# A change to a kernel

A Trainium2 kernel in Tile for eight cores. Each change is traced through the code before it is run; then its result is given, and at the end why.

## The inputs

From the reference program:

~~~python
D_MODEL = 1024
BATCH = 1
SEQ = 512
DEPTH = 1
N_META = 16
A_HEADS = 4
A_DK = 64
A_DV = 2 * A_DK
B_HEADS = 4
B_DQ = 128
B_DC = 256
B_DV = 128
IDX_HEADS = 8
IDX_DIM = 64
IDX_TOPK_MAX = 256
REL_BUCKETS = 32
REL_MAX_DIST = 128
N_BIAS_HEADS = A_HEADS + B_HEADS
D_FF = 2816
Q_BLOCK = 128
EPS = 1e-6
A_SCALE = A_DK ** -0.5
B_SCALE = B_DC ** -0.5
IN_SIZES = (
    A_HEADS * 2 * A_DK,
    A_HEADS * 2 * A_DK,
    A_HEADS * A_DV,
    B_HEADS * B_DQ,
    B_DC,
    IDX_HEADS * IDX_DIM,
    IDX_DIM,
    IDX_HEADS,
)
N_IN = sum(IN_SIZES)
IN_SPLITS = [int(v) for v in np.cumsum(IN_SIZES)[:-1]]
D_MIX = A_HEADS * A_DV + B_HEADS * B_DV
kernel_name = 'hymba_diffattn_dsa_macaron'
_drawn_inputs = setup_float32
def setup_float32(seed: int = 0) -> dict:
    key = jax.random.key(0)
    ks = jax.random.split(key, 32)
    f32 = jnp.float32
    def nrm(k, shape, scale):
        return jax.random.normal(k, shape, f32) * scale
    def gain(k, shape):
        return 1.0 + 0.02 * jax.random.normal(k, shape, f32)
    L = DEPTH
    return {
        'x': nrm(ks[0], (BATCH, SEQ, D_MODEL), 1.0),
        'meta_tokens': nrm(ks[1], (N_META, D_MODEL), 1.0),
        'rel_bias': nrm(ks[2], (REL_BUCKETS, N_BIAS_HEADS), 0.1),
        'ffn1_norm': gain(ks[3], (L, D_MODEL)),
        'ffn1_w_gate': nrm(ks[4], (L, D_MODEL, D_FF), D_MODEL ** -0.5),
        'ffn1_w_up': nrm(ks[5], (L, D_MODEL, D_FF), D_MODEL ** -0.5),
        'ffn1_w_down': nrm(ks[6], (L, D_FF, D_MODEL), D_FF ** -0.5),
        'mix_norm': gain(ks[7], (L, D_MODEL)),
        'w_in': nrm(ks[8], (L, D_MODEL, N_IN), D_MODEL ** -0.5),
        'a_q_norm': gain(ks[9], (L, A_DK)),
        'a_k_norm': gain(ks[10], (L, A_DK)),
        'a_lambda_q1': nrm(ks[11], (L, A_DK), 0.1),
        'a_lambda_k1': nrm(ks[12], (L, A_DK), 0.1),
        'a_lambda_q2': nrm(ks[13], (L, A_DK), 0.1),
        'a_lambda_k2': nrm(ks[14], (L, A_DK), 0.1),
        'a_subln': gain(ks[15], (L, A_DV)),
        'b_kv_norm': gain(ks[16], (L, B_DC)),
        'b_w_uk': nrm(ks[17], (L, B_HEADS, B_DQ, B_DC), B_DQ ** -0.5),
        'b_q_norm': gain(ks[18], (L, B_DC)),
        'b_w_uv': nrm(ks[19], (L, B_HEADS, B_DC, B_DV), B_DC ** -0.5),
        'w_out': nrm(ks[20], (L, D_MIX, D_MODEL), D_MIX ** -0.5),
        'ffn2_norm': gain(ks[21], (L, D_MODEL)),
        'ffn2_w_gate': nrm(ks[22], (L, D_MODEL, D_FF), D_MODEL ** -0.5),
        'ffn2_w_up': nrm(ks[23], (L, D_MODEL, D_FF), D_MODEL ** -0.5),
        'ffn2_w_down': nrm(ks[24], (L, D_FF, D_MODEL), D_FF ** -0.5),
    }
def setup_float32(seed=0):
    import zlib
    import numpy as np
    out = dict(_drawn_inputs(seed))
    spreads = {}
    factors = {'ffn1_norm': 4.708,
     'mix_norm': 2.72,
     'a_q_norm': 5.233,
     'a_k_norm': 5.195,
     'a_lambda_k2': 3.114,
     'a_subln': 36.935,
     'b_kv_norm': 8.0,
     'b_q_norm': 8.0,
     'ffn2_norm': 22.063,
     'rel_bias': 5.934,
     'a_lambda_k1': 2.895}
    for name, (base, spread) in spreads.items():
        noise = np.random.default_rng([zlib.crc32(name.encode()), seed]).standard_normal(out[name].shape)
        drawn = base * np.exp(spread * noise) if base else spread * noise
        out[name] = __import__('jax').numpy.asarray(drawn.astype(out[name].dtype))
    for name, factor in factors.items():
        out[name] = (out[name] * factor).astype(out[name].dtype)
    return out
def setup_inputs():
    return {k: jnp.asarray(v).astype(jnp.bfloat16) for k, v in setup_float32(0).items()}
~~~

## The kernel

This version passes the check below. Parts that the changes do not touch are left out, as marked.

~~~python
import math
import ml_dtypes
import numpy as np
import concourse.bass as bass
from concourse import mybir
BF = mybir.dt.bfloat16
FH = mybir.dt.float16
F32 = mybir.dt.float32
ALU = mybir.AluOpType
ACTF = mybir.ActivationFunctionType
AX = mybir.AxisListType
CORES = ("core_a", "core_b", "hbm")
GROUPS = [list(range(8))]
NEG = -1e30
EPS = 1e-6
W = 1056
# ... lines 17 to 26 left out
def _bucket_table():
    m = np.arange(W)
    n = 527 - m
    nn = np.maximum(n, 0)
    nf = np.maximum(nn, 1).astype(np.float32)
    large = 16 + (np.log(nf / np.float32(16)) / np.float32(math.log(8.0)) * np.float32(16)).astype(np.int32)
    b = np.where(nn < 16, nn, np.minimum(large, 31))
    oh = np.zeros((33, W), np.float32)
    oh[b, m] = 1.0
    oh[:, n < 0] = 0.0
    oh[32, n < 0] = 1.0
    return oh
def _const_tables():
    i128 = np.eye(128, dtype=np.float32)
    i64 = np.eye(64, dtype=np.float32)
    anti = np.ascontiguousarray(i64[::-1])
    stack = np.concatenate([i64, i64], 0)
    dup = np.concatenate([stack, stack], 1)
# ... lines 45 to 51 stand in the diff
        inc = cc.remote_dma_broadcast_einops(out, src, remote_sem=recv, **pattern)
        cc.wait_inc(recv, inc, acquire=[out])
        return cc.last_trigger
def _allgather(tc, out, src):
    return _send(tc, out, src, repeat="R p f -> S p R f")
def _alltoall(tc, out, src):
    return _send(tc, out, src, rearrange="R P S F -> S P R F")
def _after(tc, ins, dep):
    tc.add_manual_dep(ins.ins, dep.ins.name,
                      mybir.DependencyInfo(mybir.DependencyClass.Sync, mybir.DependencyReason.DATA), reason="order")
def kernel(tc, ins, outs):
# ... lines 63 to 65 left out
    with ExitStack() as es:
        wp = es.enter_context(tc.sbuf_pool(name="wp", bufs=1))
        sp = es.enter_context(tc.sbuf_pool(name="sp", bufs=2))
        pp = es.enter_context(tc.psum_pool(name="pp", bufs=1))
        def b1(name):
            return pp.tile([128, 512], F32, name=name, tag="b1", bufs=4)
        def b2(name):
            return pp.tile([128, 1024], F32, name=name, tag="b2", bufs=2)
        def halves(t, p0, p1):
            return t[p0:p1, :].rearrange("p (u f) -> p u f", u=2)[:, :, 0:264]
        nc.scalar.preload_act_table_set("natural_log_exp_and_others")
        cbt = nc.inline_tensor(_const_tables().astype(ml_dtypes.bfloat16), "cst_tables_bf")
        cst = nc.inline_tensor(_const_tables().astype(np.float16), "cst_tables")
        oht = nc.inline_tensor(_bucket_table().astype(np.float16), "bucket_onehot")
        ones_bf = wp.tile([128, 128], BF, name="ones_bf")
        nc.vector.memset(ones_bf[:], 1.0)
        eps1 = wp.tile([128, 1], F32, name="eps1")
        nc.vector.memset(eps1[:], EPS)
        wsrc_ = wp.tile([128, 512], BF, name="wsrc_", tag="hid")
        nc.vector.memset(wsrc_[:], 1.0)
        warm = b2("warm")
        for i in range(22):
            nc.tensor.matmul(warm[:, 0:512], ones_bf[:], wsrc_[:], start=True, stop=True)
        prow = wp.tile([32, 128], BF, name="prow")
        nc.vector.memset(prow[:], 0.0)
        xT = wp.tile([128, 8, 512], BF, name="xT", tag="xT")
        nc.sync.dma_start_transpose(out=xT[:], in_=ins["x"][0, :, :])
# ... lines 93 to 102 stand in the diff
        WG = ((2304, 2888), (512, 1024), (2048, 2304), (1024, 1536), (1536, 2048), (0, 512))
        wins = {a: wp.tile([128, 8, b - a], BF, name=f"win{a}", tag=f"win{a}") for a, b in WG}
        wuk = wp.tile([128, 4, 256], BF, name="wuk")
        wuv = wp.tile([128, 4, 2, 128], BF, name="wuv")
        wo = wp.tile([128, 8, 1024], BF, name="wo")
        def load_ffn(wg, wu, wd, n, dep=None):
            ds = []
            for wt, key in ((wg, f"ffn{n}_w_gate"), (wu, f"ffn{n}_w_up")):
                src = ins[key][0, :, :].rearrange("(c p) f -> p c f", p=128)
                ds.append(nc.sync.dma_start(out=wt[:, 0:4, :], in_=src[:, 0:4, :]))
                ds.append(nc.sync.dma_start(out=wt[:, 4:8, :], in_=src[:, 4:8, :]))
            src = ins[f"ffn{n}_w_down"][0, :, :]
            ds.append(nc.sync.dma_start(out=wd[:, 0:2, :], in_=src[0:256, :].rearrange("(c p) f -> p c f", p=128)))
            ds.append(nc.sync.dma_start(out=wd[0:96, 2, :], in_=src[256:352, :]))
# ... lines 117 to 119 left out
        wsrc = ins["w_in"][0, :, :].rearrange("(c p) f -> p c f", p=128)
        def load_win(groups, dep=None):
            for a, b in groups:
                for c0 in (0, 4):
                    d = nc.sync.dma_start(out=wins[a][:, c0:c0 + 4, :], in_=wsrc[:, c0:c0 + 4, a:b])
                    if dep is not None:
                        _after(tc, d, dep)
        load_ffn(wg1, wu1, wd1, 1)
        nc.sync.dma_start(out=cfh[:], in_=cst[:, :])
        nc.gpsimd.dma_start(out=prow[8:16, :], in_=ins["mix_norm"][0, :].rearrange("(c p) -> c p", p=128))
        nc.gpsimd.dma_start(out=prow[16:24, :], in_=ins["ffn2_norm"][0, :].rearrange("(c p) -> c p", p=128))
        nc.gpsimd.dma_start(out=prow[24:26, :], in_=ins["b_q_norm"][0, :].rearrange("(c p) -> c p", p=128))
        nc.gpsimd.dma_start(out=prow[26:27, :], in_=ins["a_subln"][:, :])
# ... lines 133 to 154 stand in the diff
        pg1_ = pp.tile([128, 8, 128], BF, name="pg1_", tag="b1", bufs=4)
        nc.tensor.transpose(pg1_[:, 0, 0:8], prow[0:8, :], I_bf[0:8, 0:8])
        g1 = wp.tile([128, 8], F32, name="g1")
        nc.vector.tensor_copy(g1[:], pg1_[:, 0, 0:8])
        pmt = pp.tile([128, 8, 128], BF, name="pmt", tag="b1", bufs=4)
        for c in range(8):
            nc.tensor.transpose(pmt[:, c, 0:16], mrow[:, c * 128:(c + 1) * 128], I_bf[0:16, 0:16])
# ... lines 162 to 168 stand in the diff
        sqm = wp.tile([128, 8, 16], BF, name="sqm")
        nc.vector.tensor_mul(sqm[:], mT[:], mT[:])
        gx = wp.tile([128, 8, 8, 66], FH, name="gx", tag="gx")
        nc.vector.tensor_tensor(gx[:, :, :, 64:66], mT[:].rearrange("p c (s t) -> p c s t", s=8),
                                g1[:].unsqueeze(2).unsqueeze(3).to_broadcast([128, 8, 8, 2]), op=ALU.mult)
        for c in range(8):
            nc.vector.tensor_scalar(gx[:, c, :, 0:64], xT[:, c, :].rearrange("p (s t) -> p s t", s=8),
                                    g1[:, c:c + 1], None, op0=ALU.mult)
        sqt = [wp.tile([128, 4, 512], BF, name=f"sqt{i}", tag=f"y1s{i}") for i in range(2)]
        for c in range(8):
            sq = sqt[c // 4][:, c % 4, :]
            if c in (0, 2, 4, 5, 7):
                nc.scalar.activation(sq, xT[:, c, :], ACTF.Square)
            else:
                nc.vector.tensor_mul(sq, xT[:, c, :], xT[:, c, :])
        ps_rs = b2("ps_rs")
# ... lines 185 to 187 left out
        def token_rs():
            for c in range(8):
                nc.tensor.matmul(ps_rs[:, 0:512], ones_bf[:], sqt[c // 4][:, c % 4, :], start=(c == 0), stop=(c == 7))
                nc.tensor.matmul(ps_rs[:, 512:528], ones_bf[:], sqm[:, c, :], start=(c == 0), stop=(c == 7))
            nc.scalar.activation(rsl[:], ps_rs[:, 0:528], ACTF.Ln, scale=1.0 / 1024, bias=eps1[:])
            nc.scalar.activation(rs1[:, :, 0:64], rsl[:, 0:512].rearrange("p (s t) -> p s t", s=8), ACTF.Exp, scale=-0.5)
            nc.scalar.activation(rs1[:, :, 64:66], rsl[:, 512:528].rearrange("p (s t) -> p s t", s=8), ACTF.Exp, scale=-0.5)
# ... lines 195 to 198 left out
        for u in range(2):
            for ib, (h0, hn) in enumerate(HB):
                sl = slice(u * 264, (u + 1) * 264)
                pg = b1("pg")
                for c in range(8):
                    nc.tensor.matmul(pg[0:hn, 0:264], wg1[:, c, h0:h0 + hn], gxf[:, c, sl], start=(c == 0), stop=(c == 7))
                pu = b1("pu")
                for c in range(8):
                    nc.tensor.matmul(pu[0:hn, 0:264], wu1[:, c, h0:h0 + hn], gxf[:, c, sl], start=(c == 0), stop=(c == 7))
                gt = sp.tile([128, 264], F32, name="gt")
                nc.vector.tensor_mul(gt[0:hn, :], pg[0:hn, 0:264], rs1f[0:hn, sl])
                st = sp.tile([128, 264], F32, name="st")
                last_silu = nc.scalar.activation(st[0:hn, :], gt[0:hn, :], ACTF.Silu)
                last_hid = nc.vector.tensor_mul(hid1[0:hn, ib, sl], pu[0:hn, 0:264], st[0:hn, :])
        with tc.issue_after(last_silu.ins):
            nc.scalar.preload_act_table_set("natural_log_exp_and_others")
        pgr = pp.tile([128, 8, 128], BF, name="pgr", tag="b1", bufs=4)
        nc.tensor.transpose(pgr[:, 0, 0:32], prow[:], I_bf[0:32, 0:32])
        gall = wp.tile([128, 32], F32, name="gall")
        nc.scalar.copy(gall[:], pgr[:, 0, 0:32])
        g2 = gall[:, 8:16]
        g3 = gall[:, 16:24]
        gbq = gall[:, 24:26]
# ... lines 222 to 237 stand in the diff
            send = wp.tile([128, 8, 4, 66], FH, name=f"y1s{q}", tag=f"y1s{q}")
            for cc in range(4):
                c = q * 4 + cc
                pd = b2("pd")
                for u in range(2):
                    for ib, (h0, hn) in enumerate(HB):
                        nc.tensor.matmul(pd[:, u * 512:u * 512 + 264], wd1[0:hn, ib, c * 128:(c + 1) * 128],
                                         hid1[0:hn, ib, u * 264:(u + 1) * 264], start=(ib == 0), stop=(ib == 2))
                for u in range(2):
                    src = pd[:, u * 512:u * 512 + 264].rearrange("p (s t) -> p s t", s=4)
                    dst = send[:, u * 4:(u + 1) * 4, cc, :]
                    if u == 0:
                        nc.scalar.copy(dst, src)
                    else:
                        nc.vector.tensor_copy(dst, src)
# ... lines 253 to 259 stand in the diff
        for q in range(2):
# ... lines 261 to 300 stand in the diff
                             start=True, stop=True)
        cmask = wp.tile([64, 528], F32, name="cmask", tag="rs1")
        nc.scalar.copy(cmask[:].rearrange("p (u f) -> p u f", u=2), halves(pm, 0, 64))
        with tc.issue_after(last_hid.ins):
            lp = wp.tile([128, 2, 64], F32, name="lp")
            nc.vector.tensor_mul(lp[:], lams[:, 0:4:2, :], lams[:, 1:4:2, :])
            ls = wp.tile([128, 2], F32, name="ls")
            nc.vector.tensor_reduce(ls[:], lp[:], axis=AX.X, op=ALU.add)
            le = wp.tile([128, 2], F32, name="le")
            nc.scalar.activation(le[:], ls[:], ACTF.Exp)
            sgn = wp.tile([128, 1], F32, name="sgn")
# ... lines 312 to 378 stand in the diff
        cm = wp.tile([66, 1], F32, name="cm")
        nc.scalar.activation(cj[:], cf[:], ACTF.Square, accum_out=cm[:])
# ... lines 381 to 389 stand in the diff
        d = nc.sync.dma_start(out=wo[:], in_=ins["w_out"][0, :, :].rearrange("(c p) f -> p c f", p=128))
        _after(tc, d, trig)
        wg2 = wp.tile([128, 8, 352], BF, name="wg2", tag="wg")
        wu2 = wp.tile([128, 8, 352], BF, name="wu2", tag="wu")
# ... lines 394 to 434 stand in the diff
            pdt = b2("pdt")
            rl = sp.tile([128, 528], FH, name="rl")
            for u in range(2):
                nc.tensor.matmul(pdt[:, u * 512:u * 512 + 264], iqB[:, i, :], ikTf[:, u * 264:(u + 1) * 264], start=True, stop=True)
            if i % 2 == 0:
                nc.scalar.activation(rl[:].rearrange("p (u f) -> p u f", u=2), halves(pdt, 0, 128), ACTF.Relu)
            else:
                nc.vector.tensor_scalar(rl[:].rearrange("p (u f) -> p u f", u=2), halves(pdt, 0, 128), 0.0, None, op0=ALU.max)
            for u in range(2):
                nc.tensor.matmul(psc[0:64, u * 512:u * 512 + 264], wst[:, i, :], rl[:, u * 264:(u + 1) * 264],
                                 start=(i == 0), stop=(i == 3))
        sc = wp.tile([64, 528], F32, name="sc", tag="ms1")
        tk = wp.tile([64, 16], F32, name="tk")
        lo, hi, rng = tk[:, 0:1], tk[:, 1:2], tk[:, 2:3]
        nc.vector.tensor_reduce(lo, halves(psc, 0, 64), axis=AX.XY, op=ALU.min)
        nc.vector.tensor_tensor(sc[:].rearrange("p (u f) -> p u f", u=2), halves(psc, 0, 64),
                                cmask[:].rearrange("p (u f) -> p u f", u=2), op=ALU.add)
        nc.vector.tensor_reduce(hi, sc[:], axis=AX.X, op=ALU.max)
        steps = wp.tile([64, N_BISECT + 1], F32, name="steps")
        powc = wp.tile([64, N_BISECT + 1], F32, name="powc")
# ... lines 455 to 461 stand in the diff
        junk = wp.tile([64, 528], BF, name="junk")
        cnt = wp.tile([64, 1], F32, name="cnt")
        s1 = wp.tile([64, 1], F32, name="s1")
        for i in range(N_BISECT):
            nc.vector.tensor_scalar(junk[:], sc[:], t[:], 0.0, op0=ALU.is_ge, op1=ALU.add, accum_out=cnt[:])
            nc.vector.tensor_scalar(s1[:], cnt[:], 127.5, steps[:, i:i + 1], op0=ALU.is_ge, op1=ALU.mult)
            nc.vector.scalar_tensor_tensor(t[:], t[:], steps[:, i + 1:i + 2], s1[:], op0=ALU.subtract, op1=ALU.add)
        hit = tk[:, 3:4]
        lot = tk[:, 4:5]
        nc.vector.tensor_add(hit, t[:], steps[:, N_BISECT:N_BISECT + 1])
        nc.vector.tensor_sub(lot, t[:], steps[:, N_BISECT:N_BISECT + 1])
        nc.vector.tensor_scalar(junk[:], sc[:], hit, 0.0, op0=ALU.is_ge, op1=ALU.add, accum_out=cnt[:])
        sc2 = wp.tile([64, 528], F32, name="sc2", tag="tsb")
        nc.vector.scalar_tensor_tensor(sc2[:], junk[:], -3e38, sc[:], op0=ALU.mult, op1=ALU.add)
# ... lines 476 to 478 left out
        for i in range(8):
            nc.gpsimd.memset(io8[:, i:i + 1], float(127 - i))
        eq = wp.tile([64, 8], F32, name="eq")
        nc.vector.tensor_scalar(eq[:], io8[:], cnt[:], None, op0=ALU.is_equal)
        pick, anyp, thr = tk[:, 5:6], tk[:, 6:7], tk[:, 7:8]
        nc.vector.tensor_reduce(anyp, eq[:], axis=AX.X, op=ALU.add)
        nc.vector.tensor_mul(eq[:], eq[:], m8[:])
        nc.vector.tensor_reduce(pick, eq[:], axis=AX.X, op=ALU.add)
        nc.vector.tensor_scalar(anyp, anyp, -1.0, 1.0, op0=ALU.mult, op1=ALU.add)
# ... lines 488 to 493 stand in the diff
            nc.vector.tensor_reduce(nm[:], halves(pl, 0, 128), axis=AX.XY, op=ALU.max, negate=True)
            P = sp.tile([128, 528], FH, name="P")
            l = sp.tile([128, 1], F32, name="l")
            nc.scalar.activation(P[:].rearrange("p (u f) -> p u f", u=2), halves(pl, 0, 128), ACTF.Exp, bias=nm[:], accum_out=l[:])
            r = sp.tile([128, 1], F32, name="r")
            nc.vector.reciprocal(r[:], l[:])
            if scale2 is not None:
                D = sp.tile([128, 64], FH, name="D64")
                nc.vector.tensor_scalar(D[:], stackI_fh, r[:], scale2, op0=ALU.mult, op1=ALU.mult)
            else:
                D = sp.tile([128, 128], FH, name="D128")
                nc.vector.tensor_scalar(D[:], I_fh, r[:], None, op0=ALU.mult)
            return P, D
        poa = b1("poa")
        for h in range(4):
            pl = b2("pl")
            b0 = (h % 2) * 64
            for u in range(2):
                o = pl[:, u * 512:u * 512 + 264]
                nc.tensor.matmul(o, qB[:, h, :], kT4[:, u * 4:(u + 1) * 4, h, :], start=True, stop=False)
                nc.tensor.matmul(o, antidup_bf[b0:b0 + 64, :], biasf[b0:b0 + 64, h // 2, u * 264:(u + 1) * 264], start=False, stop=True)
            P, D = softmax(pl, sgn[:])
            pt_ = b1("pt_")
            for r in range(8):
                nc.tensor.matmul(pt_[0:66, r * 64:(r + 1) * 64], P[:, r * 66:(r + 1) * 66], D[:], start=True, stop=True)
            PT = sp.tile([66, 512], FH, name="PT")
            nc.scalar.copy(PT[:], pt_[0:66, :])
# ... lines 521 to 524 left out
        nc.scalar.copy(oaf[:], poa[:, 0:256])
        oq = wp.tile([128, 256], BF, name="oq")
        nc.scalar.activation(oq[:], oaf[:], ACTF.Square)
        pos_ = b1("pos_")
        nc.tensor.matmul(pos_[:, 0:256], ones_bf[:], oq[:], start=True, stop=True)
        orr = wp.tile([128, 256], F32, name="orr")
        rsq(orr[:], pos_[:, 0:256], 1.0 / 128, 128)
        gs8 = wp.tile([128, 1], F32, name="gs8")
        nc.gpsimd.tensor_scalar(gs8[:], gsub, 0.8, 1.0, op0=ALU.mult, op1=ALU.mult)
        nc.vector.scalar_tensor_tensor(oT[:, 0:4, :].rearrange("p h t -> p (h t)"), oaf[:], gs8[:], orr[:], op0=ALU.mult, op1=ALU.mult)
        cT = wp.tile([128, 2, 528], FH, name="cT", tag="oh")
        for cc in range(2):
            pct = pp.tile([128, 8, 128], FH, name="pct", tag="b1", bufs=4)
# ... lines 538 to 558 stand in the diff
                    nc.tensor.matmul(pol[:, cc * 128:(cc + 1) * 128], vall[:, r, 512 + cc * 128:640 + cc * 128], PTb[:, r, :],
                                     start=(r == 0), stop=(r == 7))
            olT = sp.tile([128, 256], FH, name="olT")
            nc.vector.tensor_copy(olT[:], pol[:, 0:256])
            pob = b1("pob")
            for e in range(2):
                h = pr_ * 2 + e
                for cc in range(2):
                    nc.tensor.matmul(pob[:, e * 64:(e + 1) * 64], wuv[:, h, cc, :],
                                     olT[:, cc * 128 + e * 64:cc * 128 + (e + 1) * 64], start=(cc == 0), stop=(cc == 1))
            nc.vector.tensor_copy(oT[:, 4 + pr_ * 2:6 + pr_ * 2, :].rearrange("p h t -> p (h t)"), pob[:, 0:128])
        pw2 = b1("pwo")
# ... lines 571 to 573 left out
        h2 = wp.tile([128, 8, 64], F32, name="h2", tag="xown")
        nc.vector.tensor_add(h2[:], pw2[:].rearrange("p (c t) -> p c t", c=8), h1[:, :, 0:64])
        sq3 = wp.tile([128, 8, 64], BF, name="sq3")
        nc.scalar.activation(sq3[:], h2[:], ACTF.Square)
        pm3 = b1("pm3")
        for c in range(8):
            nc.tensor.matmul(pm3[:, 0:64], ones_bf[:], sq3[:, c, :], start=(c == 0), stop=(c == 7))
        rs3 = wp.tile([128, 64], F32, name="rs3")
        rs3_ins = rsq(rs3[:], pm3[:, 0:64], 1.0 / 1024, 128)
        h2g = wp.tile([128, 8, 64], F32, name="h2g")
        nc.vector.tensor_mul(h2g[:], h2[:], g3.unsqueeze(2).to_broadcast([128, 8, 64]))
        hn2 = wp.tile([128, 8, 64], FH, name="hn2")
        nc.vector.tensor_mul(hn2[:], h2g[:], rs3[:].unsqueeze(1).to_broadcast([128, 8, 64]))
        h2s = wp.tile([128, 8, 64], FH, name="h2s")
        nc.scalar.copy(h2s[:], h2[:])
        hall = wp.tile([128, 8, 512], FH, name="hall", tag="win512")
        last_ln = rs3_ins
        with tc.issue_after(last_ln.ins):
            nc.scalar.preload_act_table(ACTF.Silu)
# ... lines 593 to 596 left out
        hid2 = wp.tile([128, 3, 512], BF, name="hid2", tag="hid")
        for ib, (h0, hn) in enumerate(HB):
            pg = b1("pg2")
            for c in range(8):
                nc.tensor.matmul(pg[0:hn, :], wg2[:, c, h0:h0 + hn], hall4[:, :, c, :], start=(c == 0), stop=(c == 7))
            pu = b1("pu2")
            for c in range(8):
                nc.tensor.matmul(pu[0:hn, :], wu2[:, c, h0:h0 + hn], hall4[:, :, c, :], start=(c == 0), stop=(c == 7))
            st = sp.tile([128, 512], F32, name="st2", bufs=1)
            nc.scalar.activation(st[0:hn, :], pg[0:hn, :], ACTF.Silu)
            nc.vector.tensor_mul(hid2[0:hn, ib, :], pu[0:hn, :], st[0:hn, :])
        twoI = wp.tile([128, 128], FH, name="twoI")
        nc.gpsimd.tensor_scalar(twoI[:], I_fh, 2.0, 1.0, op0=ALU.mult, op1=ALU.mult)
        resf = resT[:].rearrange("p r t -> p (r t)")
        for q in range(2):
            send = wp.tile([128, 8, 2, 128], FH, name=f"y2s{q}", tag=("win2048", "bnat")[q])
            for tt in range(2):
                tb = q * 2 + tt
                pd = b2("pd2")
# ... lines 616 to 619 left out
                for u in range(2):
                    src = pd[:, u * 512:(u + 1) * 512].rearrange("p (s f) -> p s f", s=4)
                    dst = send[:, u * 4:(u + 1) * 4, tt, :]
                    if u == 0:
                        nc.scalar.copy(dst, src)
                    else:
                        nc.vector.tensor_copy(dst, src)
            recv = wp.tile([128, 8, 256], FH, name=f"y2r{q}", tag=f"y1s{q}")
            _alltoall(tc, recv[:], send[:].rearrange("p s t f -> p s (t f)"))
            pf = b1("pf")
# ... lines 630 to 633 left out
            for r in range(8):
                nc.tensor.matmul(pf[:, 0:256], I_fh, recv[:, r, :], start=False, stop=(r == 7), skip_group_check=True)
            fin = wp.tile([128, 256], BF, name=f"fin{q}")
            nc.scalar.mul(fin[:], pf[:, 0:256], 0.5)
            fall = wp.tile([128, 8, 256], BF, name=f"fall{q}", tag=f"y1r{q}")
# ... lines 639 to 643 left out
~~~

## The check

Each version is built for the chip and then run in the instruction-level simulator with its race detector on. The run must end, and the outputs must be finite and agree with the reference within bounds. A version can fail by a data race, a semaphore race, a deadlock, NaN or inf, wrong values, a read of memory that it has not written, or a refusal by the build. The simulator fills memory that was never written with NaN and refuses most reads of bytes that still belong to an earlier tile. Tile gives a tile its slot at its first write; tiles of one tag take their slots in the order in which the code first writes them, while other ready work may be reordered; a deadlock over slots is found when the kernel is built.

## Change 1, to the kernel above

~~~diff
--- before.py
+++ after.py
@@ -45,7 +45,8 @@
     antidup = np.concatenate([np.concatenate([anti, anti], 1)] * 2, 0)
     z = np.zeros((64, 64), np.float32)
     antibd = np.concatenate([np.concatenate([anti, z], 1), np.concatenate([z, anti], 1)], 0)
-    return np.concatenate([i128, stack, dup, antidup, antibd], 1)
+    bd = np.kron(np.eye(2, dtype=np.float32), np.ones((64, 64), np.float32))
+    return np.concatenate([i128, stack, dup, antidup, antibd, bd], 1)
 def _send(tc, out, src, **pattern):
     with tc.collective(replica_groups=GROUPS, shared_outs=[out], sems=1) as cc:
         (recv,) = cc.sems
@@ -93,10 +94,15 @@
         nc.scalar.dma_start(out=prow[0:8, :], in_=ins["ffn1_norm"][0, :].rearrange("(c p) -> c p", p=128))
         mrow = wp.tile([16, 1024], BF, name="mrow")
         nc.scalar.dma_start(out=mrow[:], in_=ins["meta_tokens"][:, :])
-        CW = 128 + 64 + 128 + 128 + 128
+        CW = 128 + 64 + 128 + 128 + 128 + 128
         cfh = wp.tile([128, CW], FH, name="cfh")
         cbf = wp.tile([128, CW], BF, name="cbf")
         nc.scalar.dma_start(out=cbf[:], in_=cbt[:, :])
+        relT = wp.tile([33, 8], BF, name="relT")
+        nc.vector.memset(relT[:], NEG)
+        nc.scalar.dma_start(out=relT[0:32, :], in_=ins["rel_bias"][:, :])
+        oh = wp.tile([33, W], FH, name="oh", tag="oh")
+        nc.scalar.dma_start(out=oh[:], in_=oht[:, :])
         wg1 = wp.tile([128, 8, 352], BF, name="wg1", tag="wg")
         wu1 = wp.tile([128, 8, 352], BF, name="wu1", tag="wu")
         wd1 = wp.tile([128, 3, 1024], BF, name="wd1", tag="wd")
@@ -133,22 +139,16 @@
         for i, key in enumerate(("a_q_norm", "a_k_norm")):
             nc.gpsimd.dma_start(out=prow[27 + i:28 + i, 0:64], in_=ins[key][:, :])
             nc.gpsimd.dma_start(out=prow[27 + i:28 + i, 64:128], in_=ins[key][:, :])
-        relT = wp.tile([33, 8], BF, name="relT")
-        nc.vector.memset(relT[:], NEG)
-        nc.gpsimd.dma_start(out=relT[0:32, :], in_=ins["rel_bias"][:, :])
         lams = wp.tile([128, 4, 64], BF, name="lams")
         for i, key in enumerate(("a_lambda_q1", "a_lambda_k1", "a_lambda_q2", "a_lambda_k2")):
             nc.gpsimd.dma_start(out=lams[:, i, :], in_=ins[key][0:1, :].to_broadcast([128, 64]))
         gkv = wp.tile([66, 256], BF, name="gkv")
         nc.gpsimd.dma_start(out=gkv[:], in_=ins["b_kv_norm"][0:1, :].to_broadcast([66, 256]))
-        oh = wp.tile([33, W], FH, name="oh", tag="oh")
-        nc.sync.dma_start(out=oh[:], in_=oht[:, :])
-        load_win(WG[0:3])
-        cf32 = wp.tile([64, 128], F32, name="cf32")
-        nc.gpsimd.tensor_copy(cf32[:], cfh[0:64, 192:320])
+        load_win(WG[0:5])
         I_fh = cfh[:, 0:128]
         I_bf = cbf[:, 0:128]
         stackI_fh = cfh[:, 128:192]
+        bdones_fh = cfh[:, 576:704]
         dupI_bf = cbf[:, 192:320]
         antidup_bf = cbf[:, 320:448]
         antibd_bf = cbf[:, 448:576]
@@ -162,7 +162,7 @@
         mT = wp.tile([128, 8, 16], BF, name="mT")
         nc.vector.tensor_copy(mT[:], pmt[:, :, 0:16])
         pid_v = nc.vector.partition_id()
-        pid_s = nc.sync.partition_id()
+        pid_g = nc.gpsimd.partition_id()
         def rsq(dst, src, scale, n):
             nc.scalar.activation(dst, src, ACTF.Ln, scale=scale, bias=eps1[0:n, :])
             return nc.scalar.activation(dst, dst, ACTF.Exp, scale=-0.5)
@@ -222,16 +222,42 @@
         gsub = gall[:, 26:27]
         gaq = gall[:, 27:28]
         gak = gall[:, 28:29]
+        gaq8 = wp.tile([128, 1], F32, name="gaq8")
+        nc.gpsimd.tensor_scalar(gaq8[:], gaq, 0.125, 1.0, op0=ALU.mult, op1=ALU.mult)
+        tbl = nc.dram_tensor("bias_tbl", [8, W], BF)
+        tsb = wp.tile([8, W], BF, name="tsb", tag="tsb")
+        pt = b2("ptab")
+        for u in range(2):
+            nc.tensor.matmul(pt[0:8, u * 512:u * 512 + 512], relT[:], oh[:, u * 512:(u + 1) * 512], start=True, stop=True)
+        nc.vector.tensor_copy(tsb[:, 0:1024], pt[0:8, :])
+        pt2 = b1("ptab2")
+        nc.tensor.matmul(pt2[0:8, 0:W - 1024], relT[:], oh[:, 1024:W], start=True, stop=True)
+        nc.vector.tensor_copy(tsb[:, 1024:W], pt2[0:8, 0:W - 1024])
+        nc.gpsimd.dma_start(out=tbl[:, :], in_=tsb[:])
+        bnat = wp.tile([128, 4, 528], BF, name="bnat", tag="bnat")
+        for h in range(8):
+            src = bass.AP(tbl, pid_g * (-64) + (448 + h * W), [[1, 64], [1, 528]])
+            nc.gpsimd.dma_start(out=bnat[(h % 2) * 64:(h % 2) * 64 + 64, h // 2, :], in_=src)
+        bias = wp.tile([128, 4, 8, 66], BF, name="bias")
+        for pr_ in range(4):
+            nc.gpsimd.tensor_copy(bias[:, pr_, :, 0:64], bnat[:, pr_, 16:528].rearrange("p (r t) -> p r t", r=8))
+            nc.gpsimd.tensor_copy(bias[:, pr_, :, 64:66], bnat[:, pr_, 0:16].rearrange("p (r t) -> p r t", r=8))
+        biasf = bias[:].rearrange("p a r t -> p a (r t)")
+        mrev = wp.tile([64, 528], BF, name="mrev")
+        nc.gpsimd.tensor_scalar(mrev[:], biasf[0:64, 0, :], -1e29, NEG, op0=ALU.is_lt, op1=ALU.mult)
         idn = I_fh
         xown = wp.tile([128, 8, 66], F32, name="xown", tag="xown")
         nc.vector.tensor_copy(xown[:, :, 0:64], xT[:, :, bass.ds(pid_v * 64, 64)])
         nc.vector.tensor_copy(xown[:, :, 64:66], mT[:, :, bass.ds(pid_v * 2, 2)])
         rsown = wp.tile([128, 66], F32, name="rsown")
         nc.vector.tensor_scalar(rsown[:], rs1f[:, bass.ds(pid_v * 66, 66)], 0.5, None, op0=ALU.mult)
+        rsg = wp.tile([128, 8, 66], F32, name="rsg")
+        xg = wp.tile([128, 8, 66], F32, name="xg")
+        g2b = g2.unsqueeze(2).to_broadcast([128, 8, 66])
+        nc.gpsimd.tensor_mul(xg[:], xown[:], g2b)
+        nc.gpsimd.tensor_mul(rsg[:], g2b, rsown[:].unsqueeze(1).to_broadcast([128, 8, 66]))
         h1 = wp.tile([128, 8, 66], F32, name="h1")
         hg = wp.tile([128, 8, 66], FH, name="hg")
-        hgl = wp.tile([128, 8, 66], FH, name="hgl")
-        hgf = wp.tile([128, 4, 66], F32, name="hgf")
         sq2 = wp.tile([128, 8, 66], BF, name="sq2")
         recvs = []
         for q in range(2):
@@ -253,7 +279,7 @@
             recv = wp.tile([128, 8, 264], FH, name=f"y1r{q}", tag=f"y1r{q}")
             trig = _alltoall(tc, recv[:], send[:].rearrange("p s c t -> p s (c t)"))
             recvs.append(recv)
-        load_win(WG[3:], trig)
+        load_win(WG[5:], trig)
         for d in (nc.sync.dma_start(out=wuk[:], in_=ins["b_w_uk"][0].rearrange("h d c -> d h c")),
                   nc.sync.dma_start(out=wuv[:], in_=ins["b_w_uv"][0].rearrange("h (u c) d -> c h u d", u=2))):
             _after(tc, d, trig)
@@ -261,40 +287,24 @@
             pr = b1("pr")
             for r in range(8):
                 nc.tensor.matmul(pr[:, 0:264], idn, recvs[q][:, r, :], start=(r == 0), stop=(r == 7))
-            hs = h1[:, q * 4:(q + 1) * 4, :]
-            nc.vector.tensor_mul(hs, pr[:, 0:264].rearrange("p (c t) -> p c t", c=4),
-                                 rsown[:].unsqueeze(1).to_broadcast([128, 4, 66]))
-            nc.vector.tensor_add(hs, hs, xown[:, q * 4:(q + 1) * 4, :])
-            nc.vector.tensor_mul(hgf[:], hs, g2[:, q * 4:(q + 1) * 4].unsqueeze(2).to_broadcast([128, 4, 66]))
-            nc.vector.tensor_copy(hg[:, q * 4:(q + 1) * 4, :], hgf[:])
-            nc.vector.tensor_sub(hgl[:, q * 4:(q + 1) * 4, :], hgf[:], hg[:, q * 4:(q + 1) * 4, :])
-            nc.scalar.activation(sq2[:, q * 4:(q + 1) * 4, :], hs, ACTF.Square)
-        pms = b1("pms")
-        for c in range(8):
-            nc.tensor.matmul(pms[0:66, 0:1], sq2[:, c, :], ones_bf[:, 0:1], start=(c == 0), stop=(c == 7))
+            qs = slice(q * 4, (q + 1) * 4)
+            prv = pr[:, 0:264].rearrange("p (c t) -> p c t", c=4)
+            hgf = sp.tile([128, 4, 66], F32, name="hgf", bufs=1)
+            nc.vector.tensor_mul(hgf[:], prv, rsg[:, qs, :])
+            nc.vector.tensor_add(hg[:, qs, :], hgf[:], xg[:, qs, :])
+            nc.vector.tensor_mul(h1[:, qs, :], prv, rsown[:].unsqueeze(1).to_broadcast([128, 4, 66]))
+            nc.vector.tensor_add(h1[:, qs, :], h1[:, qs, :], xown[:, qs, :])
+            nc.scalar.activation(sq2[:, qs, :], h1[:, qs, :], ACTF.Square)
+        def token_norm():
+            pms = b1("pms")
+            for c in range(8):
+                nc.tensor.matmul(pms[0:66, 128:129], sq2[:, c, :], ones_bf[:, 0:1], start=(c == 0), stop=(c == 7))
+            for c in range(8):
+                nc.tensor.matmul(pms[:, 0:66], ones_bf[:], sq2[:, c, :], start=(c == 0), stop=(c == 7))
+            rsq(rs2b[:], pms[:, 0:66], 1.0 / 1024, 128)
+            rsq(rs2[:], pms[0:66, 128:129], 1.0 / 1024, 66)
+        rs2b = wp.tile([128, 66], F32, name="rs2b")
         rs2 = wp.tile([66, 1], F32, name="rs2")
-        rsq(rs2[:], pms[0:66, 0:1], 1.0 / 1024, 66)
-        tbl = nc.dram_tensor("bias_tbl", [8, W], BF)
-        tsb = wp.tile([8, W], BF, name="tsb", tag="tsb")
-        pt = b2("ptab")
-        for u in range(2):
-            nc.tensor.matmul(pt[0:8, u * 512:u * 512 + 512], relT[:], oh[:, u * 512:(u + 1) * 512], start=True, stop=True)
-        nc.scalar.copy(tsb[:, 0:1024], pt[0:8, :])
-        pt2 = b1("ptab2")
-        nc.tensor.matmul(pt2[0:8, 0:W - 1024], relT[:], oh[:, 1024:W], start=True, stop=True)
-        nc.scalar.copy(tsb[:, 1024:W], pt2[0:8, 0:W - 1024])
-        nc.sync.dma_start(out=tbl[:, :], in_=tsb[:])
-        bnat = wp.tile([128, 4, 528], BF, name="bnat", tag="bnat")
-        for h in range(8):
-            src = bass.AP(tbl, pid_s * (-64) + (448 + h * W), [[1, 64], [1, 528]])
-            nc.sync.dma_start(out=bnat[(h % 2) * 64:(h % 2) * 64 + 64, h // 2, :], in_=src)
-        bias = wp.tile([128, 4, 8, 66], BF, name="bias")
-        for pr_ in range(4):
-            nc.gpsimd.tensor_copy(bias[:, pr_, :, 0:64], bnat[:, pr_, 16:528].rearrange("p (r t) -> p r t", r=8))
-            nc.gpsimd.tensor_copy(bias[:, pr_, :, 64:66], bnat[:, pr_, 0:16].rearrange("p (r t) -> p r t", r=8))
-        biasf = bias[:].rearrange("p a r t -> p a (r t)")
-        mrev = wp.tile([64, 528], BF, name="mrev")
-        nc.gpsimd.tensor_scalar(mrev[:], biasf[0:64, 0, :], -1e29, NEG, op0=ALU.is_lt, op1=ALU.mult)
         pm = b2("pmask")
         for u in range(2):
             nc.tensor.matmul(pm[0:64, u * 512:u * 512 + 264], antidup_bf[0:64, 0:64], mrev[:, u * 264:(u + 1) * 264],
@@ -312,67 +322,63 @@
             nc.vector.tensor_sub(sgn[:], le[:, 1:2], le[:, 0:1])
             nc.vector.tensor_scalar(sgn[:], sgn[:], -0.2, None, op0=ALU.add)
             nc.vector.memset(sgn[0:64, :], 1.0)
-        def proj(a, b, name, fine=False):
+        def wcols(a, c, n):
+            base = max(k for k in wins if k <= a)
+            return wins[base][:, c, a - base:a - base + n]
+        def proj_nat(a, b, name):
             p = b1(name)
-            base = max(k for k in wins if k <= a)
             for c in range(8):
-                nc.tensor.matmul(p[0:66, 0:b - a], hg[:, c, :], wins[base][:, c, a - base:b - base],
-                                 start=(c == 0), stop=(c == 7 and not fine))
-            if fine:
+                nc.tensor.matmul(p[0:66, 0:b - a], hg[:, c, :], wcols(a, c, b - a), start=(c == 0), stop=(c == 7))
+            return p
+        def proj_t(a, n, name):
+            p = b1(name)
+            for i in range(4):
                 for c in range(8):
-                    nc.tensor.matmul(p[0:66, 0:b - a], hgl[:, c, :], wins[base][:, c, a - base:b - base], start=False, stop=(c == 7))
+                    nc.tensor.matmul(p[:, i * n:(i + 1) * n], wcols(a + i * 128, c, 128), hg[:, c, 0:n], start=(c == 0), stop=(c == 7))
             return p
-        p1 = proj(2816, 2888, "pj1", True)
-        ik2 = wp.tile([66, 2, 64], FH, name="ik2")
-        nc.vector.tensor_scalar(ik2[:], p1[0:66, 0:64].unsqueeze(1).to_broadcast([66, 2, 64]), rs2[:], None, op0=ALU.mult)
-        iw = wp.tile([64, 8], F32, name="iw")
-        nc.vector.tensor_scalar(iw[:], p1[0:64, 64:72], rs2[0:64, :], 0.125 * 8 ** -0.5, op0=ALU.mult, op1=ALU.mult)
-        pik = pp.tile([128, 8, 128], FH, name="pik", tag="b1", bufs=4)
-        nc.tensor.transpose(pik[:, 0, 0:66], ik2[:].rearrange("p a f -> p (a f)"), I_fh[0:66, 0:66])
+        p1 = b1("pj1")
+        for c in range(8):
+            nc.tensor.matmul(p1[:, 0:66], wcols(2816, c, 64).unsqueeze(1).to_broadcast([128, 2, 64]), hg[:, c, :], start=(c == 0), stop=(c == 7))
+        for c in range(8):
+            nc.tensor.matmul(p1[:, 128:136], hg[:, c, 0:64].unsqueeze(1).to_broadcast([128, 2, 64]), wcols(2880, c, 8), start=(c == 0), stop=(c == 7))
+        token_norm()
         iks = wp.tile([128, 66], FH, name="iks")
-        nc.vector.tensor_copy(iks[:], pik[:, 0, 0:66])
+        nc.vector.tensor_mul(iks[:], p1[:, 0:66], rs2b[:])
         ikT = wp.tile([128, 8, 66], FH, name="ikT")
         _allgather(tc, ikT[:], iks[:])
-        p2 = proj(2304, 2816, "pj2", True)
-        iqs = wp.tile([64, 512], FH, name="iqs")
-        nc.scalar.mul(iqs[:], p2[0:64, :], rs2[0:64, :])
-        piq = pp.tile([128, 8, 128], FH, name="piq", tag="b1", bufs=4)
-        for i in range(4):
-            nc.tensor.transpose(piq[:, i, 0:64], iqs[:, i * 128:(i + 1) * 128], I_fh[0:64, 0:64])
-        iqB = wp.tile([128, 4, 128], FH, name="iqB")
-        nc.gpsimd.memset(iqB[:], 0.0)
-        nc.vector.tensor_copy(iqB[0:64, :, 0:64], piq[0:64, 0:4, 0:64])
-        nc.vector.tensor_copy(iqB[64:128, :, 64:128], piq[64:128, 0:4, 0:64])
-        pw = b1("pw")
-        nc.tensor.matmul(pw[:, 0:8], cf32[:], iw[:], start=True, stop=True)
         wst = wp.tile([128, 4, 64], FH, name="wst")
         for hf in range(2):
             r0 = hf * 64
             wv = wp.tile([128, 8], F32, name=f"wv{hf}")
-            nc.vector.tensor_copy(wv[r0:r0 + 64, :], pw[r0:r0 + 64, 0:8])
+            nc.vector.tensor_scalar(wv[r0:r0 + 64, :], p1[r0:r0 + 64, 128:136], 0.125 * 8 ** -0.5, None, op0=ALU.mult)
             nc.vector.tensor_mul(wst[r0:r0 + 64], stackI_fh[r0:r0 + 64, :].unsqueeze(1).to_broadcast([64, 4, 64]),
                                  wv[r0:r0 + 64, hf:8:2].unsqueeze(2).to_broadcast([64, 4, 64]))
+        iqB = wp.tile([128, 4, 128], FH, name="iqB")
+        nc.gpsimd.memset(iqB[:], 0.0)
+        p2 = proj_t(2304, 64, "pj2")
+        p2v = p2[:, 0:256].rearrange("p (i t) -> p i t", i=4)
+        rsv = rs2b[:, 0:64].unsqueeze(1).to_broadcast([128, 4, 64])
+        for hf in range(2):
+            r0 = hf * 64
+            nc.vector.tensor_mul(iqB[r0:r0 + 64, :, r0:r0 + 64], p2v[r0:r0 + 64], rsv[r0:r0 + 64])
         ksend = wp.tile([128, 4, 66], FH, name="ksend")
         vsend = wp.tile([66, 768], FH, name="vsend")
-        def group_norm(src, n, name):
-            f = wp.tile([n, 512], F32, name=name + "f", tag="gnf")
-            nc.scalar.mul(f[:], src, rs2[0:n, :])
-            s = wp.tile([n, 512], F32, name=name + "s", tag="gns")
-            nc.vector.tensor_mul(s[:], f[:], f[:])
-            m = wp.tile([n, 8], F32, name=name + "m")
-            nc.vector.tensor_reduce(m[:], s[:].rearrange("p (g d) -> p g d", g=8), axis=AX.X, op=ALU.add)
-            r = wp.tile([n, 8], F32, name=name + "r")
-            rsq(r[:], m[:], 1.0 / 64, n)
-            o = wp.tile([n, 8, 64], FH, name=name + "o")
-            nc.vector.tensor_mul(o[:], f[:].rearrange("p (g d) -> p g d", g=8), r[:].unsqueeze(2).to_broadcast([n, 8, 64]))
-            return o[:].rearrange("p g d -> p (g d)")
-        p3 = proj(512, 1024, "pj3")
-        kn = group_norm(p3[0:66, :], 66, "kn")
-        pk = pp.tile([128, 8, 128], FH, name="pk", tag="b1", bufs=4)
-        for i in range(4):
-            nc.tensor.transpose(pk[:, i, 0:66], kn[:, i * 128:(i + 1) * 128], I_fh[0:66, 0:66])
-        nc.vector.tensor_scalar(ksend[:, 0:4, :], pk[:, 0:4, 0:66], gak[:, 0:1], None, op0=ALU.mult)
-        p4 = proj(2048, 2304, "pj4")
+        def head_norm(p, n, name):
+            m = 4 * n
+            f = sp.tile([128, 4, n], F32, name=name + "f", tag="gnf", bufs=1)
+            nc.vector.tensor_mul(f[:], p[:, 0:m].rearrange("p (i t) -> p i t", i=4), rs2b[:, 0:n].unsqueeze(1).to_broadcast([128, 4, n]))
+            sq_ = sp.tile([128, 4, n], FH, name=name + "s", tag="gns", bufs=1)
+            nc.scalar.activation(sq_[:], f[:], ACTF.Square)
+            ps = b1(name + "p")
+            nc.tensor.matmul(ps[:, 0:m], bdones_fh, sq_[:].rearrange("p i t -> p (i t)"), start=True, stop=True)
+            r = sp.tile([128, 4, n], F32, name=name + "r", tag="gnr", bufs=1)
+            rsq(r[:].rearrange("p i t -> p (i t)"), ps[:, 0:m], 1.0 / 64, 128)
+            return f, r
+        p3 = proj_t(512, 66, "pj3")
+        kf, kr = head_norm(p3, 66, "kn")
+        nc.vector.scalar_tensor_tensor(ksend[:], kf[:], gak[:, 0:1], kr[:], op0=ALU.mult, op1=ALU.mult)
+        kT = wp.tile([128, 8, 264], FH, name="kT", tag="xT")
+        p4 = proj_nat(2048, 2304, "pj4")
         cf = wp.tile([66, 256], F32, name="cf")
         nc.scalar.mul(cf[:], p4[0:66, 0:256], rs2[:])
         cj = wp.tile([66, 256], F32, name="cj")
@@ -381,9 +387,8 @@
         cr = wp.tile([66, 1], F32, name="cr")
         rsq(cr[:], cm[:], 1.0 / 256, 66)
         nc.vector.scalar_tensor_tensor(vsend[:, 512:768], cf[:], cr[:], gkv[:], op0=ALU.mult, op1=ALU.mult)
-        p5 = proj(1024, 1536, "pj5")
+        p5 = proj_nat(1024, 1536, "pj5")
         nc.scalar.mul(vsend[:, 0:512], p5[0:66, :], rs2[:])
-        kT = wp.tile([128, 8, 264], FH, name="kT", tag="xT")
         _allgather(tc, kT[:], ksend[:].rearrange("p a t -> p (a t)"))
         vall = wp.tile([66, 8, 768], FH, name="vall", tag="gx")
         trig = _allgather(tc, vall[:], vsend[:])
@@ -394,41 +399,6 @@
         wd2 = wp.tile([128, 3, 1024], BF, name="wd2", tag="wd")
         load_ffn(wg2, wu2, wd2, 2, trig)
         kT4 = kT[:].rearrange("p r (a t) -> p r a t", a=4)
-        p6 = proj(1536, 2048, "pj6")
-        qbs = wp.tile([64, 512], FH, name="qbs")
-        nc.scalar.mul(qbs[:], p6[0:64, :], rs2[0:64, :])
-        pqb = pp.tile([128, 8, 128], FH, name="pqb", tag="b1", bufs=4)
-        for i in range(4):
-            nc.tensor.transpose(pqb[:, i, 0:64], qbs[:, i * 128:(i + 1) * 128], I_fh[0:64, 0:64])
-        qbT = wp.tile([128, 4, 64], FH, name="qbT")
-        nc.vector.tensor_copy(qbT[:], pqb[:, 0:4, 0:64])
-        qlT = wp.tile([128, 2, 2, 128], FH, name="qlT")
-        for pr_ in range(2):
-            pql = b1("pql")
-            for e in range(2):
-                nc.tensor.matmul(pql[e * 64:(e + 1) * 64, 0:256], qbT[:, pr_ * 2 + e, :], wuk[:, pr_ * 2 + e, :], start=True, stop=True)
-            qj = sp.tile([128, 256], F32, name="qj", bufs=1)
-            qm = sp.tile([128, 1], F32, name="qm")
-            nc.scalar.activation(qj[:], pql[:, 0:256], ACTF.Square, accum_out=qm[:])
-            qr = sp.tile([128, 1], F32, name="qr")
-            rsq(qr[:], qm[:], 1.0 / 256, 128)
-            qn = sp.tile([128, 256], FH, name="qn")
-            nc.vector.tensor_scalar(qn[:], pql[:, 0:256], qr[:], 1.0 / 16, op0=ALU.mult, op1=ALU.mult)
-            pq2 = pp.tile([128, 8, 128], FH, name="pq2", tag="b1", bufs=4)
-            for cc in range(2):
-                nc.tensor.transpose(pq2[:, cc, :], qn[:, cc * 128:(cc + 1) * 128], I_fh)
-                nc.scalar.mul(qlT[:, pr_, cc, :], pq2[:, cc, :], gbq[:, cc:cc + 1])
-        p7 = proj(0, 512, "pj7")
-        qn_ = group_norm(p7[0:64, :], 64, "qa")
-        pqa = pp.tile([128, 8, 128], FH, name="pqa", tag="b1", bufs=4)
-        for i in range(4):
-            nc.tensor.transpose(pqa[:, i, 0:64], qn_[:, i * 128:(i + 1) * 128], I_fh[0:64, 0:64])
-        qB = wp.tile([128, 4, 128], FH, name="qB")
-        nc.gpsimd.memset(qB[:], 0.0)
-        for hf in range(2):
-            r0 = hf * 64
-            nc.vector.tensor_scalar(qB[r0:r0 + 64, :, r0:r0 + 64], pqa[r0:r0 + 64, 0:4, 0:64], gaq[r0:r0 + 64, 0:1], 0.125,
-                                    op0=ALU.mult, op1=ALU.mult)
         ikTf = ikT[:].rearrange("p r t -> p (r t)")
         psc = b2("psc")
         for i in range(4):
@@ -455,7 +425,8 @@
         for i in range(N_BISECT + 1):
             nc.gpsimd.memset(powc[:, i:i + 1], 0.5 ** (i + 1))
         nc.vector.tensor_sub(rng, hi, lo)
-        nc.vector.tensor_scalar(rng, rng, 1.0001, 1e-30, op0=ALU.mult, op1=ALU.add)
+        nc.vector.tensor_scalar(rng, rng, 1.01, 1e-30, op0=ALU.mult, op1=ALU.add)
+        nc.vector.scalar_tensor_tensor(lo, rng, -1.0 / 256, lo, op0=ALU.mult, op1=ALU.add)
         nc.vector.tensor_scalar(steps[:], powc[:], rng, None, op0=ALU.mult)
         t = wp.tile([64, 1], F32, name="thr")
         nc.vector.tensor_add(t[:], lo, steps[:, 0:1])
@@ -488,6 +459,33 @@
         nc.vector.scalar_tensor_tensor(thr, anyp, lot, pick, op0=ALU.mult, op1=ALU.add)
         selm = wp.tile([64, 528], BF, name="selm")
         nc.vector.tensor_scalar(selm[:], sc[:], thr, NEG, op0=ALU.is_lt, op1=ALU.mult)
+        p7 = proj_t(0, 64, "pj7")
+        qf, qr_ = head_norm(p7, 64, "qa")
+        qB = wp.tile([128, 4, 128], FH, name="qB")
+        nc.gpsimd.memset(qB[:], 0.0)
+        for hf in range(2):
+            r0 = hf * 64
+            nc.vector.scalar_tensor_tensor(qB[r0:r0 + 64, :, r0:r0 + 64], qf[r0:r0 + 64], gaq8[r0:r0 + 64, 0:1], qr_[r0:r0 + 64],
+                                           op0=ALU.mult, op1=ALU.mult)
+        p6 = proj_t(1536, 64, "pj6")
+        qbT = wp.tile([128, 4, 64], FH, name="qbT")
+        nc.vector.tensor_mul(qbT[:], p6[:, 0:256].rearrange("p (i t) -> p i t", i=4), rs2b[:, 0:64].unsqueeze(1).to_broadcast([128, 4, 64]))
+        qlT = wp.tile([128, 2, 2, 128], FH, name="qlT")
+        for pr_ in range(2):
+            pql = b1("pql")
+            for e in range(2):
+                nc.tensor.matmul(pql[e * 64:(e + 1) * 64, 0:256], qbT[:, pr_ * 2 + e, :], wuk[:, pr_ * 2 + e, :], start=True, stop=True)
+            qj = sp.tile([128, 256], F32, name="qj", bufs=1)
+            qm = sp.tile([128, 1], F32, name="qm")
+            nc.scalar.activation(qj[:], pql[:, 0:256], ACTF.Square, accum_out=qm[:])
+            qr = sp.tile([128, 1], F32, name="qr")
+            rsq(qr[:], qm[:], 1.0 / 256, 128)
+            qn = sp.tile([128, 256], FH, name="qn")
+            nc.vector.tensor_scalar(qn[:], pql[:, 0:256], qr[:], 1.0 / 16, op0=ALU.mult, op1=ALU.mult)
+            pq2 = pp.tile([128, 8, 128], FH, name="pq2", tag="b1", bufs=4)
+            for cc in range(2):
+                nc.tensor.transpose(pq2[:, cc, :], qn[:, cc * 128:(cc + 1) * 128], I_fh)
+                nc.scalar.mul(qlT[:, pr_, cc, :], pq2[:, cc, :], gbq[:, cc:cc + 1])
         oT = wp.tile([128, 8, 64], FH, name="oT")
         def softmax(pl, scale2):
             nm = sp.tile([128, 1], F32, name="nm")
@@ -538,21 +536,29 @@
             for r in range(8):
                 nc.tensor.transpose(pct[:, r, 0:66], vall[:, r, 512 + cc * 128:640 + cc * 128], I_fh[0:66, 0:66])
             nc.scalar.copy(cT[:, cc, :].rearrange("p (r t) -> p r t", r=8), pct[:, :, 0:66])
+        pls = []
         for pr_ in range(2):
             pl = b2("plb")
+            pls.append(pl)
             for u in range(2):
                 o = pl[:, u * 512:u * 512 + 264]
                 s_ = slice(u * 264, (u + 1) * 264)
                 nc.tensor.matmul(o, qlT[:, pr_, 0, :], cT[:, 0, s_], start=True, stop=False)
                 nc.tensor.matmul(o, qlT[:, pr_, 1, :], cT[:, 1, s_], start=False, stop=False)
                 nc.tensor.matmul(o, antibd_bf, biasf[:, 2 + pr_, s_], start=False, stop=False)
-                nc.tensor.matmul(o, dupI_bf[0:64, :], selm[:, s_], start=False, stop=True)
+        for pr_ in range(2):
+            pl = pls[pr_]
+            for u in range(2):
+                nc.tensor.matmul(pl[:, u * 512:u * 512 + 264], dupI_bf[0:64, :], selm[:, u * 264:(u + 1) * 264], start=False, stop=True)
+        for pr_ in range(2):
+            pl = pls[pr_]
             P, D = softmax(pl, None)
-            pt_ = b2("ptb")
-            for r in range(8):
-                nc.tensor.matmul(pt_[0:66, r * 128:(r + 1) * 128], P[:, r * 66:(r + 1) * 66], D[:], start=True, stop=True)
-            PTb = sp.tile([66, 8, 128], FH, name="PTb", bufs=1)
-            nc.scalar.copy(PTb[:].rearrange("p r t -> p (r t)"), pt_[0:66, :])
+            PTb = sp.tile([66, 8, 128], FH, name="PTb")
+            for u in range(2):
+                pt_ = b1("ptb")
+                for r in range(4):
+                    nc.tensor.matmul(pt_[0:66, r * 128:(r + 1) * 128], P[:, (u * 4 + r) * 66:(u * 4 + r + 1) * 66], D[:], start=True, stop=True)
+                (nc.scalar.copy if u == 0 else nc.vector.tensor_copy)(PTb[:, u * 4:u * 4 + 4, :].rearrange("p r t -> p (r t)"), pt_[0:66, :])
             pol = b1("pol")
             for cc in range(2):
                 for r in range(8):
~~~

### Trace

1. Hunks in order.
- `_const_tables` gains `bd`, and `CW` goes from 576 to 704 (SBUF `cfh`, `cbf`).
- `relT` and `oh` loads move to the scalar queue, and `load_win(WG[0:5])` now runs without a dependency. `cf32` is dropped and `bdones_fh` is new.
- `pid_s` becomes `pid_g`.
- The bias table (tags `oh`, `tsb`, `bnat`; PSUM b2 `ptab`, b1 `ptab2`) moves before the FFN sends, on the gpsimd queue. `rsg`, `xg`, `gaq8` are new and `hgl` is dropped.
- The h1/hg arithmetic is rewritten; `token_norm` makes `rs2b` and `rs2`.
- Projections become `proj_t`/`proj_nat`, and `group_norm` becomes `head_norm` (sp tags `gnf`, `gns`, `gnr`).
- q projections move after the top-k, whose bracket widens.
- The B attention keeps two `plb` tiles, and `ptb` moves from b2 to b1.

2. Constants. Widths 128+64+128+128+128 sum to 576, so `bd` sits at 576:704, exactly `cfh[:, 576:704]`. Both inline tensors come from the same function, so both DMAs are 704 wide. `bd` is kron(I2, ones 64): column m sums the 64 partitions of its half. `I_bf`, `dupI_bf` and the others keep their offsets.

3. Names. `cf32` was read only by the `pw` matmul, which is removed. `group_norm`, `proj`, `hgl` and `pid_s` have no remaining printed reader. Left-out lines, such as 616-619 and 639-643, cannot be checked for `pid_s`. `rs2b` is created after `def token_norm` but before its call, so the closure resolves. `gsub`, `gaq`, `gak` precede `gaq8`.

4. Bias table. Is `oh` written before it is read? `nc.scalar.dma_start(out=oh[:], in_=oht[:, :])` precedes the matmuls, and tracked dependencies order them. `relT` is memset on all 33 rows, then rows 0:32 are overwritten; row 32 keeps NEG. `ptab` columns 0:512 and 512:1024 occupy two banks, one group each; `ptab2` takes 1056-1024 = 32 columns. VectorE reads one PSUM input and writes SBUF bf16.

Then tsb goes to `tbl`, and eight reads at `pid_g * (-64) + (448 + h * W)` follow. For pid 7, h 0 the offset is 0; for pid 0 it is 448, and 448+63+527 = 1038, inside 1056. Does the queue order the DRAM write before the reads? The Trainium skill's DMA page says two DMAs on one queue are not ordered and that the completion semaphore is needed. Tile generates the semaphores from access history on the one tensor `tbl`, so the order does not rest on the gpsimd queue. The register is read on the gpsimd engine that issues the DMA, so engine and register agree. No cast occurs (BF to BF).

5. Shared tags. `oh` is followed by `cT`, `tsb` by `sc2`, `bnat` by `y2s1`, `rs1` by `cmask`, `xT` by `kT`. The code order of first writes is unchanged within each tag, and the last readers (ptab matmuls, the `tbl` DMA, the `bias` copies, `rsown`, `xown`) all precede the successor. No wait runs backwards.

6. h1 and hg. rsg = g2·rsown and xg = g2·xown on GpSimd, all SBUF. `hgf = prv*rsg`, `hg = hgf + xg`: that is g2·(pr·rsown + xown), the old value. `h1` is the same as before. Each Vector op has at most one PSUM input, `prv`. The rounding remainder `hgl` no longer exists, so the index projections carry one fp16 rounding of `hg`.

7. `token_norm`. For c 0..7, `pms[0:66, 128:129]` is accumulated and stopped; then `pms[:, 0:66]` starts in the same bank. Does the second start harm the first? It clears bits, not data, and the first group is finished. Sequential groups are therefore safe. ones^T·sq2 puts each token's sum on all 128 partitions, so `rs2b` is [128, 66] per token. The scale is 1/1024.

8. pj1. `wcols(2816, c, 64)`: the largest key not above 2816 is 2304, so columns 512:576 of 584; `wcols(2880, c, 8)` gives 576:584. The stationary [128, 2, 64] with a zero step yields 128 columns, so p1[a·64+f, t] matches the old duplicated transposed ik. The second group, stationary `hg[:, c, 0:64]` duplicated, gives p1[a·64+t, head], which is what dup·iw gave. A zero step in a later dim is an element step along the partition and is encodable; partition dim 0 is untouched. fp16 against bf16 is mixed, both 2-byte. `p1` and `pms` hold two of four b1 slots; `iks` needs `rs2b`, which needs only `pms`, so no slot cycle forms.

9. `wv` omits rs2. Does that change values? `wst` scales all scores of a query by a positive factor; lo, hi and thresholds scale with it, and only the comparison is used later. Raw iw is a few units, far inside fp16.

10. `proj_t`. i=0, 1, 3 for a=2304 take offsets 0, 128, 384 of win2304. With n=66, columns end at 264; the four groups are sequential in one bank. Output partition p is feature i·128+p, as the old transpose gave. iqB blocks [0:64, :, 0:64] and [64:128, :, 64:128] match, and the memset of the rest precedes them. Operands start in the same quadrant.

11. `head_norm`. f is [128, 4, n] in fp32; the square in fp16 is of order 10 to a few hundred, no overflow. 264 columns through `bdones_fh` sum 64 dims, then Ln and Exp at 1/64. ksend = f·gak·r. For q, `gaq8` carries 0.125. sp tags have bufs=1: `qaf` is first written after `kf`'s reader `ksend`, so it waits forward only.

12. Top-k bracket. rng = 1.01·R, lo drops by rng/256, about 0.004R, so the top is lo0 + 1.006R, above hi. Every finite score stays inside the bracket, and rows with fewer than 128 keys settle at lo and keep all. Resolution is barely coarser.

13. B attention. `plb` 0 and 1 take both b2 slots; the A `pl` tiles are already consumed by their softmax. Each bank has one open group: start at qlT, bias, then `selm` with stop. No other start touches those banks in between, since `ptb` is now b1. `ptb` covers 4·128 = 512 columns; u=0 uses P columns 0:264, u=1 264:528, and both halves of `PTb` are written before `pol`. b1 at most holds ptb pairs, pol and pob.

14. Space. Added: rsg and xg 4224 B, PTb's second buffer 2048, gnf/gns/gnr 2640, tables 512, rs2b 264. Removed: hgl 1056, gnf/gns 4096, kno/qao 2048, iqs/qbs 2048, cf32 512, ik2 256. The totals are level.

15. Weighing. The residual doubt is numeric: dropping `hgl` can flip borderline keys, and b_q_norm and b_kv_norm at 8 make that softmax sharp. Yet `iks`, `iqB`, `rl` and `wst` were already fp16, so the added error is of the same order as what the passing version carries. The second doubt is an unseen use of `pid_s`. The riskiest new access is the `bnat` read of `tbl`, closed by Tile's dependency on `nc.gpsimd.dma_start(out=tbl[:, :], in_=tsb[:])`. The forecast is a pass, with wrong values as the nearest failure.

Verdict before the run: it passes the check (chance of passing: 77 in 100).

### Result

The version was refused by the build.

~~~text
AssertionError: matmul: the stationary operand (lhsT) lowers to [[4672, 128], [0, 2], [1, 64]], which must be a [K, M] pattern with exactly one free dimension (got 3 dims including the partition dim); slice or rearrange lhsT so its free dims merge (the compiler back end: "RHS AP can only have one free dimension")
~~~

## Trying a fix

The build refuses a stationary operand with two free dims. Its partition step 4672 is 8 × 584, the row of `win2304`, so it is `wcols(2816, c, 64).unsqueeze(1).to_broadcast([128, 2, 64])` in the first `pj1` group: [0, 2] is the zero-step copy, [1, 64] the columns. The two cannot merge, since no single step repeats 64 columns. Step 8 accepted the view as encodable. The second group makes the same slip with `hg[:, c, 0:64]`, and would be refused next. A repair can supply the same values on partitions 0:64 and 64:128 of `p1` from a plain [128, 64] stationary. Writing each half with its own closed group does so, as `pql` already does, and needs neither a duplicated SBUF copy nor a later cross-partition move.

~~~diff
--- before.py
+++ after.py
@@ -338,8 +338,10 @@
             return p
         p1 = b1("pj1")
-        for c in range(8):
-            nc.tensor.matmul(p1[:, 0:66], wcols(2816, c, 64).unsqueeze(1).to_broadcast([128, 2, 64]), hg[:, c, :], start=(c == 0), stop=(c == 7))
-        for c in range(8):
-            nc.tensor.matmul(p1[:, 128:136], hg[:, c, 0:64].unsqueeze(1).to_broadcast([128, 2, 64]), wcols(2880, c, 8), start=(c == 0), stop=(c == 7))
+        for r0 in (0, 64):
+            for c in range(8):
+                nc.tensor.matmul(p1[r0:r0 + 64, 0:66], wcols(2816, c, 64), hg[:, c, :], start=(c == 0), stop=(c == 7))
+        for r0 in (0, 64):
+            for c in range(8):
+                nc.tensor.matmul(p1[r0:r0 + 64, 128:136], hg[:, c, 0:64], wcols(2880, c, 8), start=(c == 0), stop=(c == 7))
         token_norm()
         iks = wp.tile([128, 66], FH, name="iks")
~~~

Both stationaries now have one free dim of step 1, and the four groups fill the same bytes of `p1` as before. Each group closes before the next starts, so a cleared accumulation bit harms no open sum. `p1` keeps its one b1 slot and no tile is added. What the refusal may have hidden remains: the SBUF total, a left-out use of `pid_s`, and key choices flipped by the loss of `hgl`. A pass is likelier than not. Chance of passing: 73 in 100.

The patched version passed the check.

The run confirms that plain [128, 64] stationaries build and give values within bounds; the patched version was not run on a chip. The patch cures the fault for the check and keeps the direct transposed projection. It gives up the one-pass duplication: 32 matmuls fill `p1` in place of 16. A duplicated SBUF copy of the 64 columns could mend the first loop instead. No run had only one of the two loops mended, so the change to the `hg` loop is not proven necessary by a run; it rests on the rule in the message.

## Why change 1 failed

The deciding rule comes from the message: a matmul's stationary operand must be a [K, M] pattern with exactly one free dimension. Before the change, the repeat stood elsewhere: `ik2` was filled by a VectorE operation from a `to_broadcast` input, and the head weights were doubled by the real tile `cf32`. The stationaries `hg[:, c, :]` and `cf32[:]` were plain.

On a chip. The build refuses this version, so no program exists and nothing reaches a chip.

The trace in hindsight. Step 8 reached the operand and then dismissed it. It wrote that "A zero step in a later dim is an element step along the partition and is encodable". For these stationary operands the conclusion was false. It takes the general rule for an engine operand's later dimensions as if it settled the stationary operand of a matmul, and no rule for `lhsT` itself was checked. Every printed stationary operand of the passing kernel lowers to a single free dimension, for example `hg[:, c, :]`, `iqB[:, i, :]` and `P[:, r * 66:(r + 1) * 66]`; the wider view `kT4[:, u * 4:(u + 1) * 4, h, :]` is moving. Among the printed lines, the two `pj1` loops were the first with a broadcast `lhsT`, which should have kept the question open.

Step 15 named the `bnat` read as the riskiest access and left out the broadcast operands. Its numeric doubt did not decide the result: the patched version also lacks `hgl` and passed.

To carry over. When a change feeds a broadcast or multi-dimensional view to a matmul, write out the lowered pattern of the stationary operand and check that its free dimensions merge into one; a step-0 repeat in front of a step-1 run does not.
